# A change to a kernel

A Trainium2 kernel in raw Bass. Each change is traced through the code before it is run; then its result is given, and at the end why.

## The inputs

From the reference program:

~~~python
D_MODEL = 1024
BATCH = 1
SEQ = 1024
DEPTH = 2
DEC_BATCH = 8
DEC_SEQ = 16
PAST_LEN = 1024
CHUNK = 64
A_HEADS = 8
A_KV_HEADS = 2
A_GROUP = A_HEADS // A_KV_HEADS
HEAD_DIM = 64
A_Q = A_HEADS * HEAD_DIM
A_KV = A_KV_HEADS * HEAD_DIM
WINDOW = 128
WIN_CHUNKS = WINDOW // CHUNK
ROPE_DIM = HEAD_DIM // 4
ROPE_THETA = 500000.0
CONV_CH = D_MODEL // 2
CONV_W = 31
M_HEADS = 4
M_WIDTH = D_MODEL
M_DIM = M_WIDTH // M_HEADS
QK_CONV_W = 4
D_FF = 4 * D_MODEL
EVEN_IN = A_Q + 2 * A_KV + 2 * CONV_CH
EVEN_MIX = A_Q + CONV_CH
ODD_IN = 4 * M_WIDTH + 2 * M_HEADS
N_EVEN = (DEPTH + 1) // 2
N_ODD = DEPTH // 2
EPS = 1e-6
kernel_name = 'hybrid_streaming_swa_conformer_mlstm_step'
~~~

The reference program's inputs, by name, type and shape:

~~~text
x_prompt: float32 [1, 1024, 1024]
x_sample: float32 [8, 16, 1024]
cache_swa_k: float32 [1, 8, 128, 2, 64]
cache_swa_v: float32 [1, 8, 128, 2, 64]
state_conv: float32 [1, 8, 30, 512]
state_qk_conv: float32 [1, 8, 3, 2048]
state_mlstm_C: float32 [1, 8, 4, 256, 256]
state_mlstm_n: float32 [1, 8, 4, 256]
state_mlstm_m: float32 [1, 8, 4]
norm_mix_g: float32 [2, 1024]
norm_ffn_g: float32 [2, 1024]
norm_out_g: float32 [1024]
w_in_even: float32 [1, 1024, 1792]
attn_sink: float32 [1, 8]
conv_w: float32 [1, 31, 512]
conv_b: float32 [1, 512]
conv_ln_g: float32 [1, 512]
conv_ln_b: float32 [1, 512]
w_out_even: float32 [1, 1024, 1024]
w_in_odd: float32 [1, 1024, 4104]
qk_conv_w: float32 [1, 4, 2048]
qk_conv_b: float32 [1, 2048]
gate_b_i: float32 [1, 4]
gate_b_f: float32 [1, 4]
mlstm_norm_g: float32 [1, 1024]
w_out_odd: float32 [1, 1024, 1024]
w_ff1: float32 [2, 1024, 4096]
w_ff2: float32 [2, 4096, 1024]
~~~

## The kernel

This version passes the check below. Parts that the changes do not touch are left out, as marked.

~~~python
import concourse.bass as bass
from concourse import mybir
from contextlib import ExitStack
F32 = mybir.dt.float32
F32R = mybir.dt.float32r
ALU = mybir.AluOpType
ACT = mybir.ActivationFunctionType
AX = mybir.AxisListType.X
P = 128
D = 1024
KT = D // P
TP = 1024
NB, TB = 8, 16
T = TP + NB * TB
NT = 3
TN = T // NT
EPS = 1e-6
# ... lines 18 to 35 left out
NM = T // PH
MN = NM // NT
# ... lines 38 to 79 left out
K_ID, K_ONE, K_PERM, K_CAUS, K_BLK = range(5)
# ... lines 81 to 96 left out
def build(nc, t):
    es = ExitStack()
    with es:
        def sb(name, shape, dt=F32):
            return es.enter_context(nc.sbuf_tensor(name, shape, dt))
        def sem(name):
            return es.enter_context(nc.semaphore(name))
# ... lines 104 to 106 left out
        w_raw = sb("w_raw", [P, 2, D])
        w_hi = sb("w_hi", [P, 2, D], F32R)
        w_lo = sb("w_lo", [P, 2, D], F32R)
# ... lines 110 to 114 left out
        rbc = sb("rbc", [P, T])
        mid = sb("mid", [P, 6784])
# ... lines 117 to 119 left out
        psum = es.enter_context(nc.psum_tensor("psum", [P, 8, 512], F32))
        ident = mats[:, K_ID, :]
        ones = mats[:, K_ONE, :]
# ... lines 123 to 125 left out
            def take(*shape):
                n = 1
                for s in shape:
                    n *= s
                v = buf[:, at[0]:at[0] + n]
                at[0] += n
                if len(shape) == 2:
                    v = v.rearrange("p (a b) -> p a b", a=shape[0])
                if len(shape) == 3:
                    v = v.rearrange("p (a b c) -> p a b c", a=shape[0], b=shape[1])
                return v
            return take
        take = carve(mid)
# ... lines 139 to 144 stand in the diff
        uy = take(2, NG, UCOL)
        take = carve(high)
        qT = take(4, T)
        kT = take(T)
        v128 = take(NCH, P)
        kc = take(NB, SK)
        take = carve(high)
        hst = take(CT, NB, HP)
        take = carve(high[:, T:])
        toep = take(RING, REACH, P)
        take = carve(high[:, 5 * T:])
        shifted = take(CT * NG, REACH * PH)
        taps_rev = take(CT, CW)
        same = take(GC)
        last_u = take(CT, HP)
        take = carve(mid)
# ... lines 161 to 163 left out
        take = carve(mid)
# ... lines 165 to 172 left out
        lnsq = uy.rearrange("p a g n -> p (a g n)")[:, 0:SQ_SLOTS * TN].rearrange("p (a b) -> p a b", a=SQ_SLOTS)
# ... lines 174 to 186 left out
        take = carve(mid)
# ... lines 188 to 199 left out
        wcb = take(MH, 16)
        wch = take(16)
        mend = take(16)
        ws8 = take(NB)
        sm = take(2, 8)
        wd = take(MH * 16)
        junk = take(MD)
        Q_INT, Q_WS, Q_G, Q_EM = range(4)
        cols_in, mats_in, cs_tab_in, cache_in, hist_in = [sem(n) for n in (
            "cols_in", "mats_in", "cos_sin_in", "cache_in", "hist_in")]
        x_in = [sem(f"x_in{k}") for k in range(KT)]
        w_in = [sem(f"w_in{s}") for s in range(2)]
# ... lines 212 to 218 stand in the diff
        taps_turned, taps_out, taps_in, hist_set, state_set = [sem(n) for n in (
            "taps_turned", "taps_out", "taps_in", "hist_set", "state_set")]
        toep_done, conv_sum, conv_read, bias_done = [sem(n) for n in (
            "toep_done", "conv_sum", "conv_read", "bias_done")]
        u_in = [sem(f"u_in{j}") for j in range(CT)]
        conv_in = [sem(f"conv_in{j}") for j in range(CT)]
        conv_out = [sem(f"conv_state_out{j}") for j in range(CT)]
        ln_sq, ln_v, ln_rstd, ln_scaled, ln_y, ln_hi, ln_lo = [sem("ln_" + n) for n in (
            "sq", "var", "rstd", "scaled", "y", "hi", "lo")]
        q_staged, s_done, stat_done, m_done, p_done, t_done, pt_done, ptb_done, pe_step, pv_done, den_done, o_done, ot_done, \
            ahi_done, mixed = [sem("att_" + n) for n in (
                "staged", "scores", "stat", "max", "probs", "tr", "tr_copied", "tr_last_copied", "step", "pv", "den", "out", "out_tr",
                "hi", "mixed")]
        spilled, gates_act, gate_rows, g_out = sem("spilled"), sem("gates_act"), sem("gate_rows"), sem("gate_out")
        par_in, head_set, qconv, qsilu, osig, vtr, vcp = [sem("m_" + n) for n in (
            "par_in", "head_set", "conv", "silu", "ogate", "vtr", "vcopied")]
        qh_in = [sem(f"m_hist_in{i}") for i in range(4)]
        qh_out = [sem(f"m_hist_out{i}") for i in range(4)]
        es_done, e_done, st_done, intra_done, kw_done, ab_done, tb_done, num_done, c_done, cu_done, dn_done, ss_done, \
            sc_own, sc_done, hn_done, ht_done, mix_done = [sem("m_" + n) for n in (
                "scores", "decay", "gated", "intra", "kw", "numer", "inter_scaled", "num", "delta", "state", "den",
                "ss", "pow", "scale", "hn", "hT", "mix")]
        cs_in = [sem(f"m_cs_in{s}") for s in range(NCS)]
        cs_out = [sem(f"m_cs_out{s}") for s in range(NCS)]
        qx_done, kwm_done, csc_done, csu_done, cp_out, mix_out = [sem("m_" + n) for n in (
            "qx", "kwm", "sample_delta", "sample_state", "prompt_out", "mix_out")]
        gact_own = sem("gates_act_own")
        vc_in, v_old_out, act_step = sem("cached_values_in"), sem("v_old_out"), sem("act_step")
        piece_done, piece_out = sem("piece_done"), sem("piece_out")
        back_high, back_split = sem("back_high"), sem("back_split")
# ... lines 249 to 265 stand in the diff
            d = (p_ - p + k) // 2
            if isinstance(c, int) and not 0 <= 2 * (c - d) + p_ < UNITS:
                return None
            return (c - d if d else c), p_
        def first_two(n):
            return isinstance(n, int) and n < 2
        def is_sample(c):
            return isinstance(c, int) and c >= NCH
        def result_places(c, p):
            if is_sample(c):
                b = 2 * (c - NCH) + p
                at = slice(TP + TB * b, TP + TB * (b + 1))
                return [(h_, slice(0, 4), at, psum[h_, 6 + p, P + h_.start:P + h_.stop].rearrange(
# ... lines 279 to 289 left out
        def out3(b):
            s = 3 * (b % 2)
            return psum[:, s:s + 3, 0:TN]
        def by3(v):
            return v.rearrange("p (a b) -> p a b", a=NT)
        def gain(m, k):
            return cols[:, C_G + KT * m + k:C_G + KT * m + k + 1]
        def tok(i):
            return slice(i * TN, (i + 1) * TN)
# ... lines 299 to 328 left out
        def _(pool):
# ... lines 330 to 347 left out
            def build(n):
# ... lines 349 to 353 left out
                nc.gpsimd.tensor_tensor(
                    toep[:, n % RING, :, :].rearrange("p a (c f) -> p a c f", f=PH),
                    shifted[:, n, :].rearrange("p (a f) -> p a f", f=PH).unsqueeze(2).to_broadcast(full),
                    same.unsqueeze(1).unsqueeze(3).to_broadcast(full), ALU.mult).then_inc(toep_done, 1)
# ... lines 358 to 374 left out
            def scaled(i):
                pool.wait_ge(ln_rstd, i + 1)
                nc.gpsimd.tensor_tensor(
                    conv_tok(i), conv_tok(i),
                    by_phase(zs[:, tok(i)]).unsqueeze(1).to_broadcast([P, CT, PH, MN]), ALU.mult).then_inc(ln_scaled, 1)
            def conv_split(i):
                pool.wait_ge(ln_y, CT * (i + 1))
                pool.wait_ge(block_done, B_OUT0)
                hi, lo = [v[:, CT:2 * CT, tok(i)].rearrange("p j (m f) -> p j f m", f=PH) for v in (a_hi, a_lo)]
# ... lines 384 to 387 left out
            for i in range(NT):
                scaled(i)
            single(U_OUT0 + 1, U_OUT0)
            for i in range(NT):
# ... lines 392 to 403 left out
            def head(h, last):
# ... lines 405 to 409 left out
                for p in range(NLC + 1):
                    s = p % 2
                    pool.wait_ge(ss_done, 9 * h + (p + 1))
                    nc.gpsimd.tensor_tensor(sm[:, s, 4:5], sm[:, s, 3:4], cols[:, C_POW:C_POW + 1], ALU.add)\
# ... lines 414 to 424 left out
                            .then_inc(back_high, 1)
                        pool.wait_ge(back_high, k + 1)
                        nc.gpsimd.tensor_tensor(a_lo[:, k, :], back[:, k, :], a_hi[:, k, :].bitcast(F32),
                                                ALU.subtract).then_inc(back_split, 1)
                    if p in (1, 2):
                        head_unit(p + 7)
                    if p in (7, 8) and not last:
                        head_unit(p + 3)
            with pool.Fori(0, MH - 1) as h:
                head(h, False)
            head(MH - 1, True)
            with pool.Fori(0, 3) as i:
                for s in range(2):
# ... lines 438 to 444 stand in the diff
        def _(pe):
            mm = nc.tensor.matmul
            tr = nc.tensor.transpose
            def passes(s, k, kk, b, hi, lo, first, last):
                z = 3 * (b % 2)
                n = 0
                for w, a in ((w_hi, hi), (w_hi, lo), (w_lo, hi)):
                    for i in range(NT):
                        r = mm(psum[:, z + i, 0:TN], w[:, s, k * P:(k + 1) * P], a[:, kk, tok(i)],
                               start=first and n == 0, stop=last and n == 2)
                    n += 1
                return r
            def unit(s, units, b, free, ready=None):
                pe.wait_ge(w_split, units)
                if free is not None:
                    pe.wait_ge(evicted, free)
                for k in range(KT):
                    if ready is not None:
                        ready(k)
                    r = passes(s, k, k, b, a_hi, a_lo, k == 0, k == KT - 1)
                r.then_inc(block_done, 1)
            def aux(n, cells, done=True):
                if n >= 2:
                    pe.wait_ge(aux_read, n - 1)
                bank = 6 + n % 2
                for c in cells:
                    if len(c) == 3:
                        lo_, hi_, (a, b_, st_, sp_) = c
                        r = mm(psum[:, bank, lo_:hi_], a, b_, start=st_, stop=sp_)
                    else:
                        rows_, lo_, hi_, a = c
                        r = tr(psum[0:rows_, bank, lo_:hi_], a, ident)
# ... lines 477 to 488 stand in the diff
                unit(u0 % 2, u0 + 1, b0, b0 - 1, split_ready(base, sums))
                def chunk(c):
                    for j in range(1, FK):
                        u, b = u0 + j, b0 + j
                        unit(u % 2, 8 * c + (u + 1), b, 12 * c + (b - 1))
                    for j in range(4):
                        u = u0 + FK + j
                        pe.wait_ge(w_split, 8 * c + (u + 1))
                        for o in range(2):
                            b = b0 + FK + 2 * j + o
                            pe.wait_ge(evicted, 12 * c + (b - 1))
                            for k in range(FK):
                                if j == 0 and o == 0:
                                    pe.wait_ge(h_done, FK * c + (FK * FC * (b0 > B_GATE) + k + 1 + ONE))
                                r = passes(u % 2, FK * o + k, k, b, h_hi, h_lo, k == 0, k == FK - 1)
                            r.then_inc(block_done, 1)
                with pe.Fori(0, FC - 1) as c:
                    chunk(c)
                    unit(u0 % 2, 8 * c + (u0 + 9), b0, 12 * c + (b0 + 11))
# ... lines 508 to 515 stand in the diff
                if n == 0:
                    pe.wait_ge(aux_read, AX_KROPE)
                if g == 0:
                    pe.wait_ge(u_in[j], 16 * NG)
                pe.wait_ge(toep_done, n + 1)
                if n >= BURST:
                    pe.wait_ge(conv_read, n // 2 - 1)
                for a in range(REACH):
                    r = mm(psum[:, bank, at:at + YCOL], toep[:, n % RING, REACH - 1 - a, :], uy[:, j % 2, g, a:a + YCOL],
                           start=a == 0, stop=a == REACH - 1)
                r.then_inc(conv_sum, 1)
            def rope(n, i, b, src):
                pe.wait_ge(evicted, b + 1)
                aux(n + i, [(0, TN, (mats[:, K_PERM, :], src[:, tok(i)], True, True))])
            def flip_v(g):
                if g < 4:
                    aux(AX_V + g, [(P, P * i, P * i + P, vT[:, CH * (4 * g + i):CH * (4 * g + i) + P]) for i in range(4)])
                else:
                    aux(AX_V + g, [(TB, P * i, P * i + P,
                                    vT[:, TP + TB * (4 * g - 16 + i):TP + TB * (4 * g - 15 + i)]) for i in range(4)])
            def ln_sums(i):
                pe.wait_ge(bias_done, CT)
                aux(AX_LN + i, [(0, TN, (ones, conv_tok(i, j), j == 0, j == CT - 1)) for j in range(CT)])
            def ln_squares(i):
                pe.wait_ge(ln_sq, CT * (i + 1))
                aux(AX_SQ + i, [(0, TN, (ones, lnsq[:, (CT * i + j) % SQ_SLOTS, :], j == 0, j == CT - 1))
                                for j in range(CT)])
            def beside(u):
                def ready(k):
                    if u == 11:
                        if k == 1:
                            pe.wait_ge(conv_read, CT * NG // 2)
                        if 1 <= k < 4:
                            rope(AX_KROPE, k - 1, 8, kT)
# ... lines 550 to 560 left out
            for u in range(2, U_OUT0):
                unit(u % 2, u + 1, u, u - 1, beside(u))
# ... lines 563 to 566 left out
                for i in range(NT):
# ... lines 568 to 596 left out
            def flip(c, p):
# ... lines 598 to 604 left out
                if is_sample(c):
                    tr(psum[:, 2 + 2 * p, 0:P], pr[:, p, 0:P], ident)
                    r = tr(psum[0:TB, 2 + 2 * p, P:2 * P], pr[:, p, P:SK], ident)
                else:
                    for v in range(2):
                        for g, w, k0, _ in key_blocks(c):
                            r = tr(psum[0:w, 2 + 2 * p + g, P * v:P * v + P], pr[:, p, 192 * v + k0:192 * v + k0 + w],
                                   ident)
# ... lines 613 to 634 left out
            def flip_out(c, p):
                pe.wait_ge(o_done, 2 * c + p + 1)
                tr(psum[:, 6 + p, P:2 * P], (obs if is_sample(c) else ob)[:, p, :], ident).then_inc(ot_done, 1)
# ... lines 638 to 643 left out
            pe.wait_ge(aux_read, AX_R1)
            attention_steps(pe, step)
            pe.wait_ge(mixed, 2 * NCH + NB)
            def normed_conv(k):
                if k == CT:
                    pe.wait_ge(ln_lo, NT)
            for j in range(2):
                unit(j, U_OUT0 + j + 1, j, B_OUT0 + j - 1, None if j else normed_conv)
            with pe.Fori(1, 4) as i:
                for s in range(2):
                    unit(s, 2 * i + (U_OUT0 + s + 1), s, 2 * i + (B_OUT0 + s - 1))
            ff(U_FF0, B_FF0, KT, (AX_R1, 1))
            unit(0, U_GATE + 1, B_GATE, B_GATE - 1, split_ready(2 * KT, (AX_R2, 2)))
            for j in range(3):
                unit((U_HEAD + j) % 2, U_HEAD + j + 1, B_HEAD + j, B_HEAD + j - 1)
            pe.wait_ge(gates_act, 4)
            for g in range(3):
                aux(AX_GT + g, [(P, P * i, P * i + P, rows[:, P * (4 * g + i):P * (4 * g + i + 1)])
                                for i in range(min(4, NLC + 1 - 4 * g))])
            pe.wait_ge(gate_rows, GATE_ROWS)
            aux(AX_WC, [(0, MH * 16, (ones[0:MH, :], wd[0:MH, :], True, True))])
            pe.wait_ge(aux_read, AX_R3)
            def head(h, last):
                def turn(n, src):
                    if n >= 2:
                        pe.wait_ge(vcp, 10 * h + (n - 1))
                    for j in range(2):
                        r = tr(psum[:, 6 + n % 2, P * j:P * j + P], src(j), ident)
                    r.then_inc(vtr, 1)
                for j in range(2, 6):
                    b = B_HEAD + j
                    if j > 2:
                        unit((U_HEAD + j) % 2, 8 * h + (U_HEAD + j + 1), b, 8 * h + (b - 1))
# ... lines 677 to 683 left out
                unit((U_HEAD + 6) % 2, 8 * h + (U_HEAD + 7), b, 8 * h + (b - 1))
# ... lines 685 to 687 left out
                def piece(m):
# ... lines 689 to 698 left out
                    for k in range(KT):
                        for q, (w, a) in enumerate(((w_hi, a_hi), (w_hi, a_lo), (w_lo, a_hi))):
                            r = mm(psum[:, PIECE_BANK, 0:TN], w[:, s, k * P:(k + 1) * P], a[:, k, tok(i)],
                                   start=k == 0 and q == 0, stop=k == KT - 1 and q == 2)
                    r.then_inc(piece_done if i < 2 else block_done, 1)
                def scores(p):
# ... lines 705 to 710 left out
                    mm(psum[:, s, 0:P], ident, mats[:, K_CAUS if c < NLC else K_BLK, :], start=False, stop=True)
                    for k in range(2):
                        r = mm(psum[:, s, P:2 * P], mk[:, k, q], mq[:, k, q], start=k == 0, stop=k == 1)
                    if c < NLC:
                        for k in range(2):
                            r = tr(psum[:, s, 2 * P + P * k:3 * P + P * k], mk[:, k, q], ident)
# ... lines 717 to 742 left out
                def hidden_back(p):
# ... lines 744 to 748 left out
                    for k in range(2):
                        r = tr(psum[:, 2 + k, HT:HT + P], hn[:, p % 2, P * k:P * k + P], ident)
# ... lines 751 to 781 left out
                if not last:
# ... lines 783 to 785 left out
                    unit((U_HEAD + 2) % 2, 8 * h + (U_HEAD + 11), b, 8 * h + (b - 1))
            with pe.Fori(0, MH - 1) as h:
                head(h, False)
            head(MH - 1, True)
            pe.wait_ge(mix_done, 9 * MH + ONE)
            pe.wait_ge(csu_done, 8 * MH + ONE)
            def heads_split(k):
                if k < KT - 2:
                    pe.wait_ge(back_split, k + 1)
                else:
                    pe.wait_ge(lo_done, 3 * KT + (k - KT + 3))
            for j in range(8):
                u, b = U_OUT1 + j, B_OUT1 + j
# ... lines 799 to 804 stand in the diff
            for counted in [h_done, mix_done, csu_done, mix_out, cp_out] + cs_out + qh_out:
                dve.sem_inc(counted, ONE)
            def rest(m, k, n, src=None, g=None):
                dve.wait_ge(hi_done, n)
                src = x[:, k, :] if src is None else src
                V.scalar_tensor_tensor(out=a_lo[:, k, :], in0=src, scalar=1.0 if m is None else gain(m, k),
                                       in1=a_hi[:, k, :].bitcast(F32), op0=ALU.mult, op1=ALU.subtract)\
                    .then_inc(lo_done, 1)
            def add_squares(m, k):
                n = KT * m + k
                dve.wait_ge(sq_done, n + 1)
                q = (sq, hid)[k % 2]
                if k == 0:
                    V.tensor_copy(ssq[:, :], q).then_inc(ssq_done, 1)
                else:
# ... lines 820 to 832 stand in the diff
            def residual(b, count, k, x_ready=None):
                dve.wait_ge(block_done, count)
                if x_ready is not None:
                    dve.wait_ge(x_in[k], x_ready)
                V.tensor_tensor(by3(x[:, k, :]), out3(b), by3(x[:, k, :]), ALU.add).then_inc(evicted, 1)
            def ff(b0, m, last):
                hb = FK * FC * (b0 > B_GATE)
                def up(c, j):
                    dve.wait_ge(block_done, 12 * c + (b0 + j + 1))
                    dve.wait_ge(h_done, FK * c + (hb + j + ONE))
                    V.scalar_tensor_tensor(out=by3(hid), in0=out3(b0 + j), scalar=0.0, in1=by3(rbc[:, :]),
                                           op0=ALU.max, op1=ALU.mult).then_inc(evicted, 1)
                    dve.wait_ge(hsq_done, FK * c + (hb + j + 1))
# ... lines 846 to 849 left out
                    for k in range(KT):
                        residual(b0 + FK + k, 12 * c + (b0 + FK + k + 1), k)
                for j in range(FK):
                    up(FC - 1, j)
                for k in range(KT):
                    residual(b0 + FK + k, 12 * (FC - 1) + (b0 + FK + k + 1), k)
                    if not last:
                        rest(m, k, (m if m < 3 else m + 1) * KT + k + 1)
                    add_squares(m, k)
            dve.wait_ge(cols_in, 16)
            dve.wait_ge(mats_in, 16)
            V.memset(shifted[:, :, :], 0.0)
            V.memset(hst[:, :, :, 0:HP - HIST], 0.0)
# ... lines 863 to 868 stand in the diff
            def glu(j):
                if j > 0:
                    dve.wait_ge(u_done, j)
                project(2 * j, za)
                project(2 * j + 1, zs)
                dve.wait_ge(sig_done, j + 1)
                u = ud[:, j, :, :]
                V.tensor_tensor(u[:, :, REACH - 1:PCOL], za[:, 0:TP].rearrange("p (m s) -> p s m", s=PH),
                                zs[:, 0:TP].rearrange("p (m s) -> p s m", s=PH), ALU.mult)
                V.tensor_tensor(blocks(u)[:, :, :, REACH - 1:SCOL],
                                za[:, TP:T].rearrange("p (b h s) -> p s b h", b=NB, s=PH),
                                zs[:, TP:T].rearrange("p (b h s) -> p s b h", b=NB, s=PH), ALU.mult).then_inc(u_done, 1)
            def rope(n, dst, tile):
                for i in range(NT):
                    dve.wait_ge(aux_done, n + i + 1)
                    V.tensor_tensor(za[:, tok(i)], psum[:, 6 + (n + i) % 2, 0:TN], sin[:, tok(i)], ALU.mult)\
                        .then_inc(aux_read, 1)
                    V.tensor_tensor(dst[:, tok(i)], dst[:, tok(i)], cos[:, tok(i)], ALU.mult).then_inc(rope_done, 1)
                    dve.wait_ge(aux_read, n + i + 1)
                    dve.wait_ge(rope_done, 2 * (NT * tile + i) + 1)
                    V.tensor_tensor(dst[:, tok(i)], dst[:, tok(i)], za[:, tok(i)], ALU.add).then_inc(rope_done, 1)
            rows_v = zs[:, :]
            def centre(i):
                dve.wait_ge(aux_done, AX_LN + i + 1)
                for j in range(CT):
                    r = V.scalar_tensor_tensor(out=conv_tok(i, j), in0=by_phase(psum[:, 6 + (AX_LN + i) % 2, 0:TN]),
                                               scalar=-1.0 / (CT * P), in1=conv_tok(i, j),
                                               op0=ALU.mult, op1=ALU.add)
                r.then_inc(aux_read, 1)
            def variance(i):
                n = AX_SQ + i
                dve.wait_ge(aux_done, n + 1)
                V.tensor_scalar(rows_v[:, tok(i)], psum[:, 6 + n % 2, 0:TN], 1.0 / (CT * P), EPS,
                                ALU.mult, ALU.add).then_inc(aux_read, 1)
                dve.wait_ge(aux_read, n + 1)
                V.reciprocal(rows_v[:, tok(i)], rows_v[:, tok(i)]).then_inc(ln_v, 1)
            for j in range(CT):
                glu(j)
            project(8, kT)
            project(9, vT)
            for j in range(CT):
                dve.wait_ge(conv_out[j], 32)
            project(10, qT[:, 0, :])
            dve.wait_ge(cs_tab_in, 32)
            rope(AX_KROPE, kT, 0)
# ... lines 914 to 920 stand in the diff
            project(11, qT[:, 1, :])
            for i in range(NT):
                centre(i)
            rope(AX_Q0, qT[:, 0, :], 1)
            rope(AX_Q1, qT[:, 1, :], 2)
            project(12, qT[:, 2, :])
            for i in range(NT):
                variance(i)
            rope(AX_Q2, qT[:, 2, :], 3)
            project(13, qT[:, 3, :])
            rope(AX_Q3, qT[:, 3, :], 4)
            def stage(c, p):
                n = 2 * c + p
# ... lines 934 to 940 left out
            def maxima(c, p):
                n = 2 * c + p
                width, col = (1, 4) if is_sample(c) else (2, 2 * p)
                if is_sample(c):
                    src = psum[:, p, 0:SK].unsqueeze(1)
# ... lines 946 to 955 left out
            def denominators(c, p):
                n, width = 2 * c + p, 1 if is_sample(c) else 2
                dve.wait_ge(p_done, n + 1)
                V.tensor_tensor(st[:, p, 8:8 + width], st[:, p, 6:6 + width], st[:, p, 10:10 + width], ALU.add)\
# ... lines 960 to 963 left out
                V.reciprocal(st[:, p, 12:12 + width], st[:, p, 8:8 + width]).then_inc(den_done, 1)
            def output(c, p):
# ... lines 966 to 974 left out
                else:
                    r = V.tensor_tensor(ob[:, p, :].rearrange("p (v d) -> p v d", v=2),
                                        psum[:, 6 + p, 0:P].rearrange("p (v d) -> p v d", v=2),
                                        st[:, p, 12:14].unsqueeze(2).to_broadcast([P, 2, HD]), ALU.mult)
# ... lines 979 to 1000 left out
            dve.wait_ge(rope_done, 2 * NT * 5)
# ... lines 1002 to 1016 left out
            token_scale(AX_R1, 1)
            ff(B_FF0, 2, False)
            token_scale(AX_R2, 2)
# ... lines 1020 to 1035 left out
            V.tensor_tensor(by3(gz)[0:64], gsrc[0:64], by3(rbc[:, :])[0:64], ALU.mult).then_inc(evicted, 1)
            dve.wait_ge(evicted, B_GATE + 1)
            row(V.tensor_scalar(gt[0:64, :], gz[0:64, :], cols[0:64, C_GB:C_GB + 1], None, ALU.add))
# ... lines 1039 to 1042 left out
            row(V.tensor_tensor_scan(gb[R4, :], gp[R4, :], glf[R4, :], 0.0, ALU.mult, ALU.add))
# ... lines 1044 to 1049 left out
            row(V.tensor_tensor_scan(gm[R4, :], gd[R4, :], gz[R4, :], 0.0, ALU.add, ALU.max))
            V.tensor_tensor(mend[R4, 0:8], gb[R4, LC - 1:TP:LC], gm[R4, LC - 1:TP:LC], ALU.add)
            row(V.tensor_tensor(mend[R4, 8:16], gb[R4, TP + TB - 1:T:TB], gm[R4, TP + TB - 1:T:TB], ALU.add))
            first_values(1)
            row(V.memset(gp[R4, 0:LC], 0.0))
            row(V.tensor_copy(gp[R4, LC:TP].rearrange("p (c t) -> p c t", t=LC),
                              mend[R4, 0:7].unsqueeze(2).to_broadcast([MH, NLC - 1, LC])))
            row(V.tensor_copy(gp[R4, TP:T].rearrange("p (c t) -> p c t", t=TB),
                              m0.unsqueeze(2).to_broadcast([MH, NB, TB])))
            row(V.tensor_copy(gd[R4, 0:TP].rearrange("p (c t) -> p c t", t=LC),
                              gm[R4, LC - 1:TP:LC].unsqueeze(2).to_broadcast([MH, NLC, LC])))
            row(V.tensor_copy(gd[R4, TP:T].rearrange("p (c t) -> p c t", t=TB),
                              gm[R4, TP + TB - 1:T:TB].unsqueeze(2).to_broadcast([MH, NB, TB])))
# ... lines 1063 to 1072 left out
            row(V.tensor_tensor(wd[R4, :].rearrange("p (h i) -> p h i", h=MH), wc16[R4, :].unsqueeze(1).to_broadcast([MH, MH, 16]),
                                cols[R4, C_MH:C_MH + MH * 16].rearrange("p (h i) -> p h i", h=MH), ALU.mult))
            assert rowc[0] == GATE_ROWS
            for g in range(3):
                dve.wait_ge(aux_done, AX_GT + g + 1)
                k = min(4, NLC + 1 - 4 * g)
                V.tensor_copy(rtc[:, 4 * g:4 * g + k, :, :],
                              psum[:, 6 + (AX_GT + g) % 2, 0:P * k].rearrange("p (c q r) -> p c q r", c=k, q=4)[:, :, :, 0:MH])\
                    .then_inc(aux_read, 1)
            dve.wait_ge(aux_done, AX_WC + 1)
            V.tensor_copy(wcb[:, :, :], psum[:, 6 + AX_WC % 2, 0:MH * 16].rearrange("p (h i) -> p h i", h=MH))\
                .then_inc(aux_read, 1)
            dve.wait_ge(aux_read, AX_WC + 1)
# ... lines 1086 to 1089 left out
            def head(h, last):
# ... lines 1091 to 1100 left out
                def qk_ext(j):
# ... lines 1102 to 1106 left out
                    V.tensor_tensor(e[:, QH:QH + 2 * TN].rearrange("p (a b) -> p a b", a=2), z[:, 0:2, :],
                                    by3(rbc[:, :])[:, 0:2, :], ALU.mult)
                    V.tensor_tensor(e[:, QH + 2 * TN:QH + TP], z[:, 2, 0:TP - 2 * TN], rbc[:, 2 * TN:TP], ALU.mult)
                    V.tensor_tensor(sample(e[:, QH + TP:QEXT], QH, QH + TB), sample(z[:, 2, TP - 2 * TN:TN], 0, TB),
                                    sample(rbc[:, TP:T], 0, TB), ALU.mult).then_inc(evicted, 1)
# ... lines 1112 to 1114 left out
                    dst = mk[:, i, :] if i < 2 else mq[:, i - 2, :]
                    es_ = e[:, QH + TP:QEXT].rearrange("p (b w) -> p b w", w=QH + TB)
                    for r in range(QW):
                        w = head_par[:, H_W + QW * i + r:H_W + QW * i + r + 1]
                        for part, (o, a) in enumerate((
                                (dst[:, 0:TP], e[:, r:r + TP]),
                                (sample(dst[:, TP:T], 0, TB), es_[:, :, r:r + TB]))):
                            if r == 0:
                                V.tensor_scalar(o, a, w, head_par[:, H_B + i:H_B + i + 1], ALU.mult, ALU.add)\
                                    .then_inc(qconv, 1)
                            else:
                                dve.wait_ge(qconv, 32 * h + (8 * i + 2 * r + part - 1))
                                V.scalar_tensor_tensor(out=o, in0=a, scalar=w, in1=o, op0=ALU.mult, op1=ALU.add)\
# ... lines 1128 to 1135 left out
                V.tensor_tensor(by3(mo[:, 0, :]), out3(B_HEAD + 6), by3(rbc[:, :]), ALU.mult).then_inc(evicted, 1)
                dve.wait_ge(mix_out, 16 * h + ONE)
                def piece(m):
# ... lines 1139 to 1147 left out
                    dst = mo[:, 1, tok(i)] if j == 7 else mv[:, j - 8, tok(i)]
                    V.tensor_tensor(dst, psum[:, PIECE_BANK, 0:TN], rbc[:, tok(i)], ALU.mult)\
# ... lines 1150 to 1157 left out
                def numerator(p):
# ... lines 1159 to 1161 left out
                    V.tensor_tensor(num[:, s, 0:MA], psum[:, 2, 0:MA], tB[:, s, 0:MA], ALU.add).then_inc(num_done, 1)
# ... lines 1163 to 1170 left out
                    V.reciprocal(sm[:, s, 2:3], sm[:, s, 1:2]).then_inc(dn_done, 1)
# ... lines 1172 to 1176 left out
                def gate_out(p):
# ... lines 1178 to 1180 left out
                    dve.wait_ge(osig, 4 * h + (LC * c // TN + 2))
# ... lines 1182 to 1186 left out
                def updated(b):
# ... lines 1188 to 1190 left out
                    V.scalar_tensor_tensor(out=m, in0=m, scalar=wch[:, 8 + b:9 + b], in1=psum[:, 4:6, 0:MA],
                                           op0=ALU.mult, op1=ALU.add).then_inc(csu_done, 1)
                gated(0)
                for p in range(NLC + 1):
# ... lines 1195 to 1198 left out
                    if c < NLC:
                        dve.wait_ge(c_done, 8 * h + (c + 1))
                        V.scalar_tensor_tensor(out=cst[:, :, :], in0=cst[:, :, :], scalar=wch[:, c:c + 1],
                                               in1=psum[:, 4:6, 0:MA], op0=ALU.mult, op1=ALU.add).then_inc(cu_done, 1)
# ... lines 1203 to 1222 left out
            token_scale(AX_R3, 3)
            ff(B_FF1, 4, True)
            token_scale(AX_R4, 4)
            for k in range(KT - POOL_Y):
                V.scalar_tensor_tensor(out=x[:, k, :], in0=x[:, k, :], scalar=gain(4, k), in1=rbc[:, :],
                                       op0=ALU.mult, op1=ALU.mult).then_inc(y_done, 1)
        @block.scalar
        def _(act):
            A = nc.scalar.activation
            dma = act.dma_start
            def high_part(m, k, src=None):
                src = x[:, k, :] if src is None else src
                A(a_hi[:, k, :], src, ACT.Copy, scale=1.0 if m is None else gain(m, k)).then_inc(hi_done, 1)
            def square(m, k):
                n = KT * m + k
                if n >= 2:
                    act.wait_ge(ssq_done, n - 1)
# ... lines 1240 to 1246 stand in the diff
                    act.wait_ge(evicted, 12 * c + (b0 + j + 1))
                    A(h_hi[:, j, :], hid, ACT.Square)
                    A(hid, hid, ACT.Square).then_inc(hsq_done, 1)
                with act.Fori(0, FC) as c:
                    for j in range(FK):
                        up(c, j)
                for k in range(KT):
                    act.wait_ge(evicted, 12 * (FC - 1) + (b0 + FK + k + 1))
                    if not last:
                        high_part(m, k)
                    square(m, k)
                    if not last:
                        dma(t["x_spill"][k], x[:, k, :]).then_inc(spilled, 16)
            dma(cols[:, :], t["cols"]).then_inc(cols_in, 16)
            dma(mats[:, :, :], t["mats"]).then_inc(mats_in, 16)
            for k in range(KT):
                dma(x[:, k, :], t["x"][k]).then_inc(x_in[k], 16)
            for j in range(CT):
                dma(hst[:, j, :, HP - HIST:HP], t["conv_hist"][j]).then_inc(hist_in, 16)
            dma(kc[:, :, 0:WIN], t["kcache"]).then_inc(cache_in, 16)
            act.wait_ge(cols_in, 16)
# ... lines 1268 to 1278 stand in the diff
            act.wait_ge(pads, 1)
            for j in range(CT):
                A(blocks(ud[:, j, :, :])[:, :, :, 0:REACH - 1], hst[:, j, :, :].rearrange("p b (a s) -> p s b a", s=PH),
                  ACT.Copy).then_inc(hist_set, 1)
            def spread(j):
                act.wait_ge(evicted, 2 * j + 2)
                A(zs, zs, ACT.Sigmoid).then_inc(sig_done, 1)
                act.wait_ge(u_done, j + 1)
                act.wait_ge(pads, 2)
                act.wait_ge(hist_set, CT)
                if j >= 2:
                    act.wait_ge(conv_in[j - 2], 16 * NG)
                for g in range(NG):
                    dma(uy[:, j % 2, g, :], ud[GC * g:GC * (g + 1), j, :, :]).then_inc(u_in[j], 16)
                u = ud[:, j, :, :]
                A(last_u[:, j, :].rearrange("p (m s) -> p s m", s=PH), u[:, :, PCOL - HP // PH:PCOL], ACT.Copy)
                A(hst[:, j, :, :].rearrange("p b (a s) -> p s b a", s=PH), blocks(u)[:, :, :, SCOL - HP // PH:SCOL],
# ... lines 1296 to 1299 left out
            def gather(b):
                for m in range(BURST // 2 * b, BURST // 2 * (b + 1)):
# ... lines 1302 to 1304 left out
                    dst = uy[:, j % 2, g:g + 2, 0:NM]
                    A(dst[:, :, 0:TP // PH], src[:, :, 0:TP // PH], ACT.Copy)
                    A(dst[:, :, TP // PH:NM].rearrange("p h (b w) -> p h b w", b=NB),
# ... lines 1308 to 1313 left out
            def conv_bias(j):
                act.wait_ge(conv_in[j], 16 * NG)
                A(ud[:, j, :, 0:NM], ud[:, j, :, 0:NM], ACT.Identity, bias=cols[:, C_CB + j:C_CB + j + 1])\
# ... lines 1317 to 1336 left out
            for n in range(CT * NT):
                i, j = divmod(n, CT)
                act.wait_ge(aux_read, AX_LN + i + 1)
                if n >= SQ_SLOTS:
                    act.wait_ge(aux_done, AX_SQ + (n - SQ_SLOTS) // CT + 1)
                A(by_phase(lnsq[:, n % SQ_SLOTS, :]), conv_tok(i, j), ACT.Square).then_inc(ln_sq, 1)
            for i in range(NT):
                act.wait_ge(ln_v, i + 1)
                A(zs[:, tok(i)], zs[:, tok(i)], ACT.Sqrt).then_inc(ln_rstd, 1)
            for i in range(NT):
                act.wait_ge(ln_scaled, i + 1)
                for j in range(CT):
                    A(conv_tok(i, j), conv_tok(i, j), ACT.Silu, bias=cols[:, C_LB + j:C_LB + j + 1],
                      scale=cols[:, C_LG + j:C_LG + j + 1]).then_inc(ln_y, 1)
            def probs(c, p):
# ... lines 1352 to 1361 left out
                for v, a, w in cells:
                    A(pr[:, p, a:a + w], psum[:, p, a:a + w], ACT.Exp, bias=st[:, p, 2 + v:3 + v], scale=ATT_SCALE,
                      accum_out=st[:, p, 6 + v:7 + v])
                col = C_SINK + (4 if is_sample(c) else 2 * p)
                for v, _, _ in cells:
                    r = A(st[:, p, 10 + v:11 + v], cols[:, col + v:col + v + 1], ACT.Exp, bias=st[:, p, 2 + v:3 + v])
                r.then_inc(p_done, 1)
            def copy_first(c, p):
# ... lines 1370 to 1373 left out
                if is_sample(c):
                    A(pT[:, p, 0, :], psum[:, 2 + 2 * p, 0:P], ACT.Copy)
                    r = A(pT[0:TB, p, 1, :], psum[0:TB, 2 + 2 * p, P:2 * P], ACT.Copy)
                else:
                    w = CH if isinstance(c, int) and c == 0 else P
                    r = A(pT[0:w, p, 0:2, :], psum[0:w, 2 + 2 * p, 0:2 * P].rearrange("p (v q) -> p v q", v=2), ACT.Copy)
                r.then_inc(pt_done, 1)
            def result_high(c, p):
# ... lines 1382 to 1384 left out
                for h_, k, at, src in result_places(c, p):
                    r = A(a_hi[h_, k, at], src, ACT.Copy)
# ... lines 1387 to 1393 left out
            act.wait_ge(ln_lo, NT)
# ... lines 1395 to 1412 left out
            A(gz[32:36, :], gt[32:36, :], ACT.Abs).then_inc(gact_own, 1)
            act.wait_ge(gact_own, 1)
            A(gz[32:36, :], gz[32:36, :], ACT.Exp, scale=-1.0).then_inc(gact_own, 1)
            act.wait_ge(gact_own, 2)
            A(gz[32:36, :], gz[32:36, :], ACT.Ln, bias=1.0).then_inc(gates_act, 1)
            act.wait_ge(gate_rows, GATE_TO_EXP)
            for q in (0, 32, 96):
                r = A(rows[q:q + MH, :], rows[q:q + MH, :], ACT.Exp)
                if q:
                    r.then_inc(gates_act, 1)
            A(wc16[0:MH, :], wc16[0:MH, :], ACT.Exp).then_inc(gates_act, 1)
            dma(t["m_out"], mend[0:MH, :]).then_inc(g_out, 16)
            act.wait_ge(gate_rows, GATE_ROWS + 2)
            def head(h, last):
# ... lines 1427 to 1441 left out
                def turned(n, dst):
                    act.wait_ge(vtr, 10 * h + (n + 1))
                    A(dst, psum[:, 6 + n % 2, 0:MD], ACT.Copy).then_inc(vcp, 1)
                for i in range(4):
# ... lines 1446 to 1457 left out
                    dst = mk[:, i, :] if i < 2 else mq[:, i - 2, :]
                    A(dst, dst, ACT.Silu).then_inc(qsilu, 1)
# ... lines 1460 to 1463 left out
                A(mo[:, 0, :], mo[:, 0, :], ACT.Sigmoid).then_inc(osig, 1)
                act.wait_ge(head_set, 2 * h + 2)
                def decay(p):
                    s = p % 2
                    act.wait_ge(es_done, 9 * h + (p + 1))
                    A(eM[:, s, :], psum[:, s, 0:P], ACT.Exp, bias=rth[:, SEQ[p], Q_G:Q_G + 1]).then_inc(e_done, 1)
                def keys(c):
# ... lines 1471 to 1474 left out
                    A(kw[:, s, :], psum[:, z, 2 * P:2 * P + MD], ACT.Copy, scale=rth[:, c, Q_WS:Q_WS + 1])\
                        .then_inc(kw_done, 1)
                def inter(p):
                    s, z = p % 2, 3 if SEQ[p] < NLC else STREAM_BANK
                    act.wait_ge(ab_done, 9 * h + (p + 1))
                    A(tB[:, s, 0:MA], psum[:, z, 0:MA], ACT.Copy, scale=rth[:, SEQ[p], Q_INT:Q_INT + 1])\
                        .then_inc(tb_done, 1)
                def sumsq(p):
                    s = p % 2
                    act.wait_ge(dn_done, 27 * h + (3 * p + 3))
                    A(junk, num[:, s, 0:MD], ACT.Square, scale=sm[:, s, 2:3], accum_out=sm[:, s, 3:4])\
                        .then_inc(ss_done, 1)
                def masked_keys(b):
                    if b >= 2:
                        act.wait_ge(csc_done, 8 * h + (b - 1))
                    A(kwm[:, b % 2, :], ks, ACT.Copy, scale=ws8[:, b:b + 1]).then_inc(kwm_done, 1)
# ... lines 1491 to 1494 left out
                def ogate(m):
# ... lines 1496 to 1499 left out
                    A(mo[:, 1, tok(m)], mo[:, 1, tok(m)], ACT.Sigmoid).then_inc(osig, 1)
# ... lines 1501 to 1558 left out
            for i in range(POOL_Y):
                k = KT - POOL_Y + i
                act.wait_ge(y_pool, i + 1)
                A(x[:, k, :], x[:, k, :], ACT.Copy, scale=gain(4, k)).then_inc(y_scaled, 1)
# ... lines 1563 to 1573 left out
def _lay_out(i):
# ... lines 1575 to 1581 left out
    x = np.concatenate([i["x_prompt"][0], i["x_sample"].reshape(NB * TB, D)])
# ... lines 1583 to 1585 left out
    glu = w[:, 768:].reshape(D, 2, CT, P).transpose(0, 2, 1, 3).reshape(D, 2 * half)
    q = w[:, :512].reshape(D, 2, 4, HD).transpose(0, 2, 1, 3).reshape(D, 512)
    wo = i["w_out_even"][0]
    wo = np.concatenate([wo[:512].reshape(2, 4, HD, D).transpose(1, 0, 2, 3).reshape(512, D), wo[512:]])
# ... lines 1590 to 1596 left out
    gates = np.zeros((D, P), w.dtype)
    gates[:, 0:MH] = w[:, 4 * D:4 * D + MH]
    gates[:, 32:32 + MH] = w[:, 4 * D + MH:]
    heads = w[:, :4 * D].reshape(D, 4, MH, MD)[:, [2, 1, 0, 3]].transpose(0, 2, 1, 3).reshape(D, 4 * D)
# ... lines 1601 to 1619 left out
    c[:, C_POW] = MD * EPS
# ... lines 1621 to 1638 left out
    cos, sin = np.ones((P, T), np.float32), np.zeros((P, T), np.float32)
# ... lines 1640 to 1663 left out
def _put_back(r):
    import numpy as np
    y = r["y"].reshape(D, T).T
    out = [y[:TP][None], y[TP:].reshape(NB, TB, D)]
# ... lines 1668 to 1671 left out
    def from_heads(v):
# ... lines 1673 to 1676 left out
        return v.reshape(v.shape[:-4] + (2 * D,))
    qp = from_heads(r["qk_p"]).reshape(1, 1, QH, 2 * D)
    qs = from_heads(r["qk_s"]).reshape(1, NB, QH, 2 * D)
# ... lines 1680 to 1703 left out
~~~

## The check

Each version is built for the chip and then run in the instruction-level simulator with its race detector on. The run must end, and the outputs must be finite and agree with the reference within bounds. A version can fail by a data race, a semaphore race, a deadlock, NaN or inf, wrong values, a read of memory that it has not written, or a refusal by the build. The simulator fills memory that was never written with NaN and refuses most reads of bytes that still belong to an earlier tile.

## Change 1, to the kernel above

~~~diff
--- before.py
+++ after.py
@@ -139,6 +139,7 @@
         ssq = take(T)
         sq = take(T)
         hid = take(T)
+        scale9 = mid[:, 6760:6760 + T // P]
         take = carve(low)
         ud = take(CT, PH, UCOL)
         vT = take(T)
@@ -212,7 +213,8 @@
         split_step, w_high, w_split = sem("split_step"), sem("w_high"), sem("w_split")
         block_done, evicted = sem("block_done"), sem("evicted")
         sq_done, ssq_done = sem("sq_done"), sem("ssq_done")
-        aux_done, aux_read, rsum_done, rbc_done = [sem(n) for n in ("aux_done", "aux_read", "rsum_done", "rbc_done")]
+        aux_done, aux_read, rsum_done = [sem(n) for n in ("aux_done", "aux_read", "rsum_done")]
+        root_done, diag_done = sem("root_done"), sem("diag_done")
         hi_done, lo_done, hsq_done, h_done = [sem(n) for n in ("hi_done", "lo_done", "hsq_done", "h_done")]
         pads, sig_done, u_done, rope_done, kc_done, kv_out = [sem(n) for n in (
             "pads", "sig_done", "u_done", "rope_done", "kc_done", "kv_out")]
@@ -249,17 +251,20 @@
         mix_back = [sem(f"mix_back{h}") for h in range(MH)]
         y_done, y_pool, y_scaled, y_out = sem("y_done"), sem("y_pool"), sem("y_scaled"), sem("y_out")
         block = es.enter_context(nc.Block())
-        AX_R0, AX_KROPE, AX_V = 0, 3, 6
-        AX_LN = 12
+        RS = 1 + NT
+        AX_R0 = 0
+        AX_KROPE = AX_R0 + RS
+        AX_V = AX_KROPE + NT
+        AX_LN = AX_V + 6
         AX_Q0, AX_Q1 = AX_LN + NT, AX_LN + 2 * NT
         AX_SQ = AX_Q1 + NT
         AX_Q2, AX_Q3 = AX_SQ + NT, AX_SQ + 2 * NT
         AX_R1 = AX_Q3 + NT
-        AX_R2 = AX_R1 + NT
-        AX_GT = AX_R2 + NT
+        AX_R2 = AX_R1 + RS
+        AX_GT = AX_R2 + RS
         AX_WC = AX_GT + 3
         AX_R3 = AX_WC + 1
-        AX_R4 = AX_R3 + NT
+        AX_R4 = AX_R3 + RS
         UNITS = 2 * NCH + NB
         def earlier(c, p, k):
             p_ = (p - k) % 2
@@ -438,7 +443,7 @@
                     u = U_OUT1 + 2 + s
                     split(u % 2, i + (u // 2 + 1), 2 * i + (u + 1), 2 * i + (B_OUT1 + s + 1))
             ff(U_FF1, B_FF1)
-            pool.wait_ge(rbc_done, 5)
+            pool.wait_ge(aux_read, AX_R4 + RS)
             for k in range(KT - POOL_Y, KT):
                 nc.gpsimd.tensor_tensor(x[:, k, :], x[:, k, :], rbc[:, :], ALU.mult).then_inc(y_pool, 1)
         @block.tensor
@@ -477,12 +482,17 @@
                 r.then_inc(aux_done, 1)
             def token_sums(n, m):
                 pe.wait_ge(ssq_done, KT * (m + 1))
+                aux(n, [(i, i + 1, (ssq[:, P * i:P * (i + 1)], ones[:, 0:1], True, True)) for i in range(T // P)])
+            def token_rows(n, m):
                 for i in range(NT):
-                    aux(n + i, [(0, TN, (ones, ssq[:, tok(i)], True, True))])
+                    pe.wait_ge(diag_done, NT * m + i + 1)
+                    aux(n + 1 + i, [(0, TN, (ones, ssq[:, tok(i)], True, True))])
             def split_ready(base, sums=None):
                 def ready(k):
-                    if sums and k == KT - 2:
+                    if sums and k == KT - 3:
                         token_sums(*sums)
+                    if sums and k == KT - 1:
+                        token_rows(*sums)
                     pe.wait_ge(lo_done, base + k + 1)
                 return ready
             def ff(u0, b0, base, sums):
@@ -508,8 +518,12 @@
                 chunk(FC - 1)
             pe.wait_ge(mats_in, 16)
             unit(0, 1, 0, None, split_ready(0))
-            token_sums(AX_R0, 0)
-            unit(1, 2, 1, None)
+            def first_sums(k):
+                if k == 4:
+                    token_sums(AX_R0, 0)
+                if k == 6:
+                    token_rows(AX_R0, 0)
+            unit(1, 2, 1, None, first_sums)
             def conv(n):
                 j, g = divmod(n, NG)
                 bank, at = 6 + n % BURST // 2, 256 * (n % 2)
@@ -799,6 +813,7 @@
                 unit(u % 2, u + 1, b, b - 1, heads_split if j == 0 else None)
             ff(U_FF1, B_FF1, 3 * KT + 2, (AX_R3, 3))
             token_sums(AX_R4, 4)
+            token_rows(AX_R4, 4)
         @block.vector
         def _(dve):
             V = nc.vector
@@ -820,13 +835,22 @@
                     dve.wait_ge(ssq_done, n)
                     V.tensor_tensor(ssq[:, :], ssq[:, :], q, ALU.add).then_inc(ssq_done, 1)
             def token_scale(n, m):
+                dve.wait_ge(aux_done, n + 1)
+                V.tensor_scalar(scale9, psum[:, 6 + n % 2, 0:T // P], 1.0 / D, EPS, ALU.mult, ALU.add)\
+                    .then_inc(aux_read, 1)
+                dve.wait_ge(aux_read, n + 1)
+                V.reciprocal(scale9, scale9).then_inc(rsum_done, 1)
+                dve.wait_ge(root_done, m + 1)
+                three = [P, NT, P]
                 for i in range(NT):
-                    dve.wait_ge(aux_done, n + i + 1)
-                    V.tensor_scalar(rbc[:, tok(i)], psum[:, 6 + (n + i) % 2, 0:TN], 1.0 / D, EPS, ALU.mult, ALU.add)\
-                        .then_inc(aux_read, 1)
-                dve.wait_ge(aux_read, n + NT)
-                V.reciprocal(rbc[:, :], rbc[:, :]).then_inc(rsum_done, 1)
-                dve.wait_ge(rbc_done, m + 1)
+                    V.tensor_tensor(ssq[:, tok(i)].rearrange("p (a b) -> p a b", a=NT),
+                                    ident.unsqueeze(1).to_broadcast(three),
+                                    scale9[:, NT * i:NT * (i + 1)].unsqueeze(2).to_broadcast(three), ALU.mult)\
+                        .then_inc(diag_done, 1)
+                for i in range(NT):
+                    dve.wait_ge(aux_done, n + 2 + i)
+                    V.tensor_copy(rbc[:, tok(i)], psum[:, 6 + (n + 1 + i) % 2, 0:TN]).then_inc(aux_read, 1)
+                dve.wait_ge(aux_read, n + RS)
             def project(b, dst):
                 dve.wait_ge(block_done, b + 1)
                 V.tensor_tensor(by3(dst), out3(b), by3(rbc[:, :]), ALU.mult).then_inc(evicted, 1)
@@ -863,6 +887,7 @@
             V.tensor_reduce(same, ident.rearrange("p (c f) -> p c f", f=PH), AX, ALU.add).then_inc(pads, 1)
             for k in range(KT):
                 rest(0, k, k + 1)
+            for k in range(KT):
                 add_squares(0, k)
             V.memset(ud[:, :, :, 0:REACH - 1], 0.0).then_inc(pads, 1)
             token_scale(AX_R0, 0)
@@ -914,7 +939,7 @@
             for g in range(6):
                 dve.wait_ge(aux_done, AX_V + g + 1)
                 n, dst = (P, v128[:, 4 * g:4 * g + 4, :]) if g < 4 else (TB, v16[0:TB, 4 * g - 16:4 * g - 12, :])
-                V.tensor_copy(dst, psum[0:n, 6 + g % 2, :].rearrange("p (a b) -> p a b", a=4)).then_inc(aux_read, 1)
+                V.tensor_copy(dst, psum[0:n, 6 + (AX_V + g) % 2, :].rearrange("p (a b) -> p a b", a=4)).then_inc(aux_read, 1)
             dve.wait_ge(cache_in, 16)
             dve.wait_ge(rope_done, 2 * NT)
             V.tensor_copy(kc[:, :, WIN:SK], sample(kT[:, TP:T], 0, TB)).then_inc(kc_done, 1)
@@ -1240,7 +1265,7 @@
                 A((sq, hid)[k % 2], x[:, k, :], ACT.Square).then_inc(sq_done, 1)
             def root(m):
                 act.wait_ge(rsum_done, m + 1)
-                A(rbc[:, :], rbc[:, :], ACT.Sqrt).then_inc(rbc_done, 1)
+                A(scale9, scale9, ACT.Sqrt).then_inc(root_done, 1)
             def ff(b0, m, last):
                 hb = FK * FC * (b0 > B_GATE)
                 def up(c, j):
@@ -1268,11 +1293,12 @@
             for k in range(KT):
                 act.wait_ge(x_in[k], 16)
                 high_part(0, k)
+            for k in range(KT):
                 square(0, k)
             act.wait_ge(lo_done, KT)
             act.wait_ge(sq_done, KT)
             root(0)
-            act.wait_ge(rbc_done, 1)
+            act.wait_ge(aux_read, AX_R0 + RS)
             dma(cos, t["cos"]).then_inc(cs_tab_in, 16)
             dma(sin, t["sin"]).then_inc(cs_tab_in, 16)
             act.wait_ge(hist_in, 16 * CT)
~~~

### Trace

1. Hunks in order.
 - `scale9 = mid[:, 6760:6760 + T // P]`: columns 6760..6768 of `mid`, which has 6784.
 - `rbc_done` goes; `root_done` and `diag_done` come.
 - The `AX_*` numbers are recomputed with RS = 4.
 - Pool's last wait becomes `aux_read` >= AX_R4 + RS.
 - PE: `token_sums` becomes one aux of nine one-column matmuls; `token_rows` adds three aux; calls move to k = KT-3 and KT-1, for the first norm to k = 4 and 6 of unit 1, and one is added after `token_sums(AX_R4, 4)`.
 - DVE: `token_scale` is rewritten; the first `rest` and `add_squares` loops are split; the V copy takes parity AX_V + g.
 - ACT: `root` works on `scale9`; the first loop is split; the wait before the `cos`/`sin` DMAs becomes `aux_read` >= 4.

2. Shapes. T = 1024 + 128 = 1152, T // P = 9, TN = 384 = 3·128. Sums: stationary `ssq[:, P*i:P*(i+1)]` is 128 by 128, moving `ones[:, 0:1]` is 128 by 1, so the output is 128 partitions by column i. Partition t of column i holds the channel sum of token 128i + t. The diagonal: `ident.unsqueeze(1).to_broadcast(three)` is [128,3,128]; `scale9[:, 3i:3i+3].unsqueeze(2)` broadcasts to the same; the output is 384 columns of `ssq` split by a = 3. Then ones.T @ ssq gives, in every row, scale9[b, 3i+a] at column 128a + b, which is the token's scale. The arithmetic matches the old broadcast sum, and rsqrt is still reciprocal then Sqrt.

3. PSUM columns. Do nine `start=True` matmuls in one bank spoil each other? The Trainium skill's PSUM page says `first_mm` clears bits, not data. Each group is a single matmul and adds nothing later, so columns 0..8 keep their values. All nine are written before DVE reads `0:T // P`. The matmuls complete in program order per the Trainium skill's TensorE page, so the one increment on the last suffices.

4. Numbers. R0 = 0..3, KROPE = 4..6, V = 7..12, LN = 13, Q0 = 16, Q1 = 19, SQ = 22, Q2 = 25, Q3 = 28, R1 = 31..34, R2 = 35..38, GT = 39..41, WC = 42, R3 = 43..46, R4 = 47..50. Each norm increments `aux_done` four times on PE, and `aux_read` once for the tensor_scalar plus three for the copies. Both agree with RS. AX_V turned odd: `flip_v` uses bank 6 + (AX_V+g)%2 through `aux`, and the DVE copy now uses the same. The rope, centre, variance, GT and WC readers all compute parity from their names. Conv starts at `aux_read` >= AX_KROPE = 4, after every R0 read.

5. First norm by hand. PE unit 1 uses banks 3..5. At k = 4 it waits `ssq_done` >= 8. ACT issues eight `high_part`, then squares, with square k waiting on `ssq_done` k-1; DVE issues eight `rest`, then eight adds. Neither waits on unit 1, so 8 is reached. aux(0) writes bank 6. DVE waits `aux_done` 1, writes `scale9`, increments `aux_read` to 1, waits on it, and takes the reciprocal. ACT's `root(0)` waits `rsum_done` 1 and raises `root_done`. DVE then issues three diagonals before any copy. PE at k = 6: aux(1) in bank 7 after `diag_done` 1; aux(2) in bank 6 waits `aux_read` 1, already met; aux(3) in bank 7 waits `aux_read` 2, which comes from copy i = 0 on `aux_done` 2. No cycle.

6. A middle norm. R1: PE at k = 5 has passed `lo_done` for k = 0..4 and waits `ssq_done` 16. In the printed `ff`, DVE does `rest` and `add_squares` for all k without needing this unit. aux(31) waits `aux_read` 30, aux(32) 31, aux(33) 32, aux(34) 33. `diag_done` waits are 4, 5, 6, and DVE's m = 1 diagonals bring 3 to 6. For R4 the waits are 13..15, aux(47)..aux(50), and Pool waits 51, which is the total. The placement of `root(1)` to `root(4)` is in lines left out; nothing printed makes ACT wait for the blocked unit before them.

7. Does the diagonal overwrite `ssq` while PE still reads the sums? DVE's chain begins at `aux_done` n+1, which follows all nine reads. Could the next `tensor_copy(ssq, q)` overtake a row matmul? DVE waits `aux_done` n+2, n+3, n+4 before it leaves `token_scale`. Within the norm, PE reads only `tok(i)` after `diag_done` i+1 while DVE writes other columns.

8. Does DVE read its own writes unordered? tensor_scalar to reciprocal is closed by `dve.wait_ge(aux_read, n + 1)`; reciprocal to Sqrt by `rsum_done`; Sqrt to diagonal by `root_done`; copies to later uses of `rbc` by `dve.wait_ge(aux_read, n + RS)`. The last add on `ssq` reaches the diagonal through `ssq_done`, PE and `aux_done`. Pool's first read of `rbc` follows 51.

9. Who else owns columns 6760..6768? `ssq`, `sq` and `hid` end at 3456 if `mid` is carved from column 0. In the head carving the last item printed is `junk` (256 columns); `mend`, which a DMA reads, lies at least 344 columns before that carving's end, so at most at 6440. ACT's last `junk` write precedes R3 through the mix chain. The other carvings' ends are not printed. The startup writers visible here, the `cos` and `sin` DMAs, are held until `aux_read` 4, after the diagonals read `scale9` and PE read `ssq`.

10. Does ACT now run ahead of the `ssq` readers? Formerly `rsum_done` meant that all sums were read; now `root` ends before the rows are read. At R0 the new wait covers it. For R1 and R2 the next printed ACT work follows `evicted` or `gate_rows`, both raised by DVE after `token_scale`. Lines 1395 to 1412 are left out, so an early write into `mid` there cannot be ruled out.

11. Legality. ACT and DVE touch `scale9` in SBUF, DVE has one PSUM input, and all starts lie on partition 0. Nothing found fails. The riskiest new access is the diagonal written over `ssq`, closed by `aux_done` n+1 before it and n+2..n+4 after it. The forecast is a pass, with the unprinted carvings and ACT lines as the remaining risk.

Verdict before the run: it passes the check (chance of passing: 80 in 100).

### Result

The version passed the check. It also gave the right result on a Trainium2 chip.

## Why change 1 passed

A near version failed with a data race:

~~~text
PsumBankConflict: PSUM bank conflict (core 0): DVE READ(psum) and the earlier PE WRITE(psum) both use PSUM bank 6, partitions 0-31, and nothing orders them: the earlier instruction is PE instruction #1011 and engine DVE is only synchronized with PE instructions through #1007.
Prior Instruction I-2098 :  PE Matmult out=[dt.float32@psum_set+3456:[[4096, 128], [1, 128]]] in=[dt.float32@mats_set:[[640, 128], [1, 128]], dt.float32@low_set+6208:[[9792, 128], [1, 128]]] start_tensor_calc=True stop_tensor_calc=True is_transpose=True tile_size=(128, 128) tile_position=(0, 0)  update:S[aux_done]++1
[cut]
~~~

From that version to this one:

~~~diff
--- before.py
+++ after.py
@@ -940,5 +940,5 @@
                 dve.wait_ge(aux_done, AX_V + g + 1)
                 n, dst = (P, v128[:, 4 * g:4 * g + 4, :]) if g < 4 else (TB, v16[0:TB, 4 * g - 16:4 * g - 12, :])
-                V.tensor_copy(dst, psum[0:n, 6 + g % 2, :].rearrange("p (a b) -> p a b", a=4)).then_inc(aux_read, 1)
+                V.tensor_copy(dst, psum[0:n, 6 + (AX_V + g) % 2, :].rearrange("p (a b) -> p a b", a=4)).then_inc(aux_read, 1)
             dve.wait_ge(cache_in, 16)
             dve.wait_ge(rope_done, 2 * NT)
~~~

The near version broke at a reader that names its bank by a local index, `6 + g % 2`, instead of the turn number. The diff makes each norm use `RS = 1 + NT`, four aux turns instead of three, so `AX_V` moves from 6 to 7. PE places turn n in `bank = 6 + n % 2`. While `AX_V` was 6, `6 + g % 2` named the same bank; at 7 it names the other one.

In the near version the copy for g = 0 waits `aux_done` 8, so turn 7 has finished in bank 7, yet it reads bank 6. PE may then be writing turn 8 there, since that turn waits only for `aux_read` 7, which the three `kT` rope reads already supply.

The message fits: the PE output at 3456 is 6·512 + 384, the fourth transpose in bank 6, and #1011 is four instructions after #1007, the last that DVE is known to follow. The pair is likely g = 0 on DVE against g = 1 on PE; the message does not number the DVE read.

`psum[0:n, 6 + (AX_V + g) % 2, :]` makes reader and writer agree. The deciding rule comes from the code's own parity and the message: a wait on turn n does not cover turn n+1, which PE may already be writing in the other bank. The PSUM page of the Trainium skill adds that such an overlap is a hardware error.

The trace in hindsight. The forecast was right. Step 4 decided it: it recounted AX_V as 7 and found `flip_v` and the DVE copy on one parity.

Step 6 is false for R1: "In the printed `ff`, DVE does `rest` and `add_squares` for all k". The printed `ff(B_FF0, 2, False)` comes after `token_scale(AX_R1, 1)` and feeds norm 2; the squares of norm 1 come from left-out lines before it.

Steps 6, 9 and 10 rested partly on left-out lines: the `root` calls, the ends of other carvings and ACT's work around R1 and R2. The pass settles these for the checked run: no deadlock and no reported race on `ssq` or `scale9`.

To carry over. When a change alters how many turns a shared pair of PSUM banks takes, recompute the parity of every later user, and look for readers that name the bank by a local index instead of the running turn number.
